# Output projection with layer norm: a third operand buffer and a last tile finished by halves; forgetting attention: a second score bank and a relocated warm-up product

A Trainium2 kernel in raw Bass, reviewed for correctness before it was run.

## The reference

~~~python
import jax, jax.numpy as jnp
from jax import lax
import numpy as np
D_MODEL = 1024
BATCH = 1
SEQ = 1024
DEPTH = 2
D_PLE = 256
N_MIXERS = 2
GDN_HEADS = 8
GDN_DK = 128
GDN_DV = 128
GDN_CONV = 4
GDN_CHUNK = 64
GDN_QK = GDN_HEADS * GDN_DK
GDN_V = GDN_HEADS * GDN_DV
GDN_IN = 2 * GDN_QK + 2 * GDN_V + 2 * GDN_HEADS
FOX_HEADS = 16
FOX_DH = 64
FOX_BLOCK = 128
FOX_W = FOX_HEADS * FOX_DH
FOX_IN = 4 * FOX_W + FOX_HEADS
N_GDN = (DEPTH + 1) // 2
N_FOX = DEPTH // 2
DN_ALPHA = (2 * DEPTH) ** 0.25
DN_BETA = (8 * DEPTH) ** -0.25
LN_EPS = 1e-5
RMS_EPS = 1e-6
kernel_name = 'hybrid_gdn_fox_deepnorm_ple'
F32 = jnp.float32
def layer_norm(x, g, b):
    xf = x.astype(F32)
    mu = jnp.mean(xf, -1, keepdims=True)
    var = jnp.mean(jnp.square(xf - mu), -1, keepdims=True)
    return ((xf - mu) * lax.rsqrt(var + LN_EPS) * g + b).astype(x.dtype)
def rms_norm(x, g):
    xf = x.astype(F32)
    return (xf * lax.rsqrt(jnp.mean(xf * xf, -1, keepdims=True) + RMS_EPS) * g).astype(x.dtype)
def l2_normalize(x):
    xf = x.astype(F32)
    return xf * lax.rsqrt(jnp.sum(xf * xf, -1, keepdims=True) + RMS_EPS)
def causal_depthwise_conv(x, w):
    K, C = w.shape
    return lax.conv_general_dilated(x, w[:, None, :].astype(x.dtype), window_strides=(1,),
                                    padding=[(K - 1, 0)], dimension_numbers=('NWC', 'WIO', 'NWC'),
                                    feature_group_count=C)
def gated_delta_rule(q, k, v, beta, g):
    B, S, H, dk = q.shape
    dv = v.shape[-1]
    C = GDN_CHUNK
    N = S // C
    def to_chunks(t):
        return t.astype(F32).reshape(B, N, C, H, *t.shape[3:]).swapaxes(2, 3)
    q = to_chunks(q) * (dk ** -0.5)
    k = to_chunks(k)
    v = to_chunks(v)
    beta = to_chunks(beta)
    g = jnp.cumsum(to_chunks(g), axis=-1)
    causal = jnp.tril(jnp.ones((C, C), bool))
    strict = jnp.tril(jnp.ones((C, C), bool), -1)
    decay = jnp.exp(jnp.where(causal, g[..., :, None] - g[..., None, :], -jnp.inf))
    kb = k * beta[..., None]
    L = jnp.where(strict, jnp.einsum('bnhid,bnhjd->bnhij', kb, k) * decay, 0.0)
    eye = jnp.eye(C, dtype=F32)
    rhs = jnp.concatenate([v * beta[..., None], kb * jnp.exp(g)[..., None]], axis=-1)
    sol = lax.linalg.triangular_solve(eye + L, rhs, left_side=True, lower=True, unit_diagonal=True)
    u, w = sol[..., :dv], sol[..., dv:]
    a_qk = jnp.where(causal, jnp.einsum('bnhid,bnhjd->bnhij', q, k) * decay, 0.0)
    q_dec = q * jnp.exp(g)[..., None]
    k_dec = k * jnp.exp(g[..., -1:] - g)[..., None]
    g_last = jnp.exp(g[..., -1])
    def step(state, xs):
        q_c, k_c, u_c, w_c, a_c, gl = xs
        v_new = u_c - jnp.einsum('bhcd,bhde->bhce', w_c, state)
        o_c = jnp.einsum('bhcd,bhde->bhce', q_c, state) + jnp.einsum('bhij,bhje->bhie', a_c, v_new)
        state = state * gl[..., None, None] + jnp.einsum('bhcd,bhce->bhde', k_c, v_new)
        return state, o_c
    xs = tuple(jnp.moveaxis(t, 1, 0) for t in (q_dec, k_dec, u, w, a_qk, g_last))
    s0 = jnp.zeros((B, H, dk, dv), F32)
    _, o = lax.scan(step, s0, xs)
    return o.transpose(1, 0, 3, 2, 4).reshape(B, S, H, dv)
def gdn_mixer(x, w_in, conv_w, a_log, dt_bias, norm_g, w_out):
    B, S, _ = x.shape
    h = x @ w_in
    qkv, z, b_raw, a_raw = jnp.split(h, [2 * GDN_QK + GDN_V, 2 * GDN_QK + 2 * GDN_V,
                                         2 * GDN_QK + 2 * GDN_V + GDN_HEADS], axis=-1)
    qkv = jax.nn.silu(causal_depthwise_conv(qkv, conv_w))
    q, k, v = jnp.split(qkv, [GDN_QK, 2 * GDN_QK], axis=-1)
    q = l2_normalize(q.reshape(B, S, GDN_HEADS, GDN_DK))
    k = l2_normalize(k.reshape(B, S, GDN_HEADS, GDN_DK))
    v = v.reshape(B, S, GDN_HEADS, GDN_DV)
    beta = jax.nn.sigmoid(b_raw.astype(F32))
    g = -jnp.exp(a_log.astype(F32)) * jax.nn.softplus(a_raw.astype(F32) + dt_bias.astype(F32))
    o = gated_delta_rule(q, k, v, beta, g)
    o = rms_norm(o, norm_g) * jax.nn.silu(z.reshape(B, S, GDN_HEADS, GDN_DV).astype(F32))
    return o.reshape(B, S, GDN_V).astype(x.dtype) @ w_out
def forgetting_attention(q, k, v, c):
    B, S, H, Dh = q.shape
    nb = S // FOX_BLOCK
    kf = k.astype(F32)
    vf = v.astype(F32)
    c_t = c.transpose(0, 2, 1)
    q_blocks = (q.astype(F32) * (Dh ** -0.5)).reshape(B, nb, FOX_BLOCK, H, Dh).transpose(1, 0, 3, 2, 4)
    c_blocks = c_t.reshape(B, H, nb, FOX_BLOCK).transpose(2, 0, 1, 3)
    key_pos = jnp.arange(S)
    def one_block(args):
        qb, cb, blk = args
        logits = jnp.einsum('bhtd,bshd->bhts', qb, kf) + cb[..., None] - c_t[:, :, None, :]
        q_pos = blk * FOX_BLOCK + jnp.arange(FOX_BLOCK)
        logits = jnp.where(key_pos[None, :] <= q_pos[:, None], logits, -jnp.inf)
        probs = jax.nn.softmax(logits, axis=-1)
        return jnp.einsum('bhts,bshd->bthd', probs, vf)
    o = lax.map(one_block, (q_blocks, c_blocks, jnp.arange(nb)))
    return o.transpose(1, 0, 2, 3, 4).reshape(B, S, H, Dh)
def fox_mixer(x, w_in, b_f, q_norm_g, k_norm_g, w_out):
    B, S, _ = x.shape
    h = x @ w_in
    q, k, v, z, f_raw = jnp.split(h, [FOX_W, 2 * FOX_W, 3 * FOX_W, 4 * FOX_W], axis=-1)
    q = rms_norm(q.reshape(B, S, FOX_HEADS, FOX_DH), q_norm_g)
    k = rms_norm(k.reshape(B, S, FOX_HEADS, FOX_DH), k_norm_g)
    v = v.reshape(B, S, FOX_HEADS, FOX_DH)
    log_f = jax.nn.log_sigmoid(f_raw.astype(F32) + b_f.astype(F32))
    c = jnp.cumsum(log_f, axis=1)
    o = forgetting_attention(q, k, v, c)
    o = o * jax.nn.silu(z.reshape(B, S, FOX_HEADS, FOX_DH).astype(F32))
    return o.reshape(B, S, FOX_W).astype(x.dtype) @ w_out
def setup_inputs(seed: int = 0) -> dict:
    key = jax.random.key(seed)
    ks = jax.random.split(key, 20)
    nrm = jax.random.normal
    x = nrm(ks[0], (BATCH, SEQ, D_MODEL), F32)
    p = nrm(ks[1], (DEPTH, BATCH, SEQ, D_PLE), F32)
    ln_g = 1.0 + 0.02 * nrm(ks[2], (DEPTH, D_MODEL), F32)
    ln_b = 0.02 * nrm(ks[3], (DEPTH, D_MODEL), F32)
    ple_w_gate = nrm(ks[4], (DEPTH, D_MODEL, D_MODEL), F32) * D_MODEL ** -0.5
    ple_w_proj = nrm(ks[5], (DEPTH, D_PLE, D_MODEL), F32) * D_PLE ** -0.5
    gdn_w_in = nrm(ks[6], (N_GDN, D_MODEL, GDN_IN), F32) * D_MODEL ** -0.5
    gdn_conv_w = nrm(ks[7], (N_GDN, GDN_CONV, 2 * GDN_QK + GDN_V), F32) * GDN_CONV ** -0.5
    gdn_a_log = jnp.log(jax.random.uniform(ks[8], (N_GDN, GDN_HEADS), F32, 1.0, 16.0))
    dt = jnp.exp(jax.random.uniform(ks[9], (N_GDN, GDN_HEADS), F32, np.log(1e-3), np.log(1e-1)))
    gdn_dt_bias = dt + jnp.log(-jnp.expm1(-dt))
    gdn_norm_g = 1.0 + 0.02 * nrm(ks[10], (N_GDN, GDN_DV), F32)
    gdn_w_out = nrm(ks[11], (N_GDN, GDN_V, D_MODEL), F32) * (GDN_V ** -0.5) * DN_BETA
    fox_w_in = nrm(ks[12], (N_FOX, D_MODEL, FOX_IN), F32) * D_MODEL ** -0.5
    fox_b_f = jax.random.uniform(ks[13], (N_FOX, FOX_HEADS), F32, 1.0, 5.0)
    fox_q_norm_g = 1.0 + 0.02 * nrm(ks[14], (N_FOX, FOX_DH), F32)
    fox_k_norm_g = 1.0 + 0.02 * nrm(ks[15], (N_FOX, FOX_DH), F32)
    fox_w_out = nrm(ks[16], (N_FOX, FOX_W, D_MODEL), F32) * (FOX_W ** -0.5) * DN_BETA
    return {'x': x, 'p': p, 'ln_g': ln_g, 'ln_b': ln_b, 'ple_w_gate': ple_w_gate,
            'ple_w_proj': ple_w_proj, 'gdn_w_in': gdn_w_in, 'gdn_conv_w': gdn_conv_w,
            'gdn_a_log': gdn_a_log, 'gdn_dt_bias': gdn_dt_bias, 'gdn_norm_g': gdn_norm_g,
            'gdn_w_out': gdn_w_out, 'fox_w_in': fox_w_in, 'fox_b_f': fox_b_f,
            'fox_q_norm_g': fox_q_norm_g, 'fox_k_norm_g': fox_k_norm_g, 'fox_w_out': fox_w_out}
def reference(x, p, ln_g, ln_b, ple_w_gate, ple_w_proj, gdn_w_in, gdn_conv_w, gdn_a_log,
              gdn_dt_bias, gdn_norm_g, gdn_w_out, fox_w_in, fox_b_f, fox_q_norm_g,
              fox_k_norm_g, fox_w_out):
    for i in range(DEPTH):
        j = i // N_MIXERS
        if i % N_MIXERS == 0:
            y = gdn_mixer(x, gdn_w_in[j], gdn_conv_w[j], gdn_a_log[j], gdn_dt_bias[j],
                          gdn_norm_g[j], gdn_w_out[j])
        else:
            y = fox_mixer(x, fox_w_in[j], fox_b_f[j], fox_q_norm_g[j], fox_k_norm_g[j],
                          fox_w_out[j])
        x = layer_norm(DN_ALPHA * x + y, ln_g[i], ln_b[i])
        gate = jax.nn.sigmoid((x @ ple_w_gate[i]).astype(F32))
        x = x + (gate * (p[i] @ ple_w_proj[i]).astype(F32)).astype(x.dtype)
    return x
_drawn_inputs = setup_inputs
def setup_inputs(seed=0):
    import zlib
    import numpy as np
    out = dict(_drawn_inputs(seed))
    spreads = {}
    factors = {'gdn_norm_g': 8.0, 'fox_q_norm_g': 8.0, 'fox_k_norm_g': 8.0}
    for name, (base, spread) in spreads.items():
        noise = np.random.default_rng([zlib.crc32(name.encode()), seed]).standard_normal(out[name].shape)
        drawn = base * np.exp(spread * noise) if base else spread * noise
        out[name] = __import__('jax').numpy.asarray(drawn.astype(out[name].dtype))
    for name, factor in factors.items():
        out[name] = (out[name] * factor).astype(out[name].dtype)
    return out
~~~

## The kernel before

This version passed the check below.

Parts that the change does not touch are left out, as marked.

~~~python
import numpy as np
from contextlib import ExitStack
import concourse.bass as bass
from concourse import mybir
F32 = mybir.dt.float32
F32R = mybir.dt.float32r
ALU = mybir.AluOpType
ACT = mybir.ActivationFunctionType
P = 128
D = 1024
T = 1024
KT = D // P
NT = T // P
HALF = 512
H = 8
DK = 128
TAPS = 4
BIG = 1e30
RMS_EPS = 1e-6
LN_EPS = 1e-5
ALPHA = float((2 * 2) ** 0.25)
LEVELS = 6
class Phase(ExitStack):
# ... lines 24 to 27 left out
    def sb(self, name, shape, dtype=F32):
        return self.enter_context(self.nc.sbuf_tensor(f"{self.name}_{name}", shape, dtype))
    def ps(self, name, shape):
        return self.enter_context(self.nc.psum_tensor(f"{self.name}_{name}", shape, F32))
    def sem(self, name):
        self.semaphores.append(self.nc.alloc_semaphore(f"{self.name}_{name}"))
        return self.semaphores[-1]
    def clear(self):
        self.nc.clear_and_free_semaphores(self.semaphores)
# ... lines 37 to 45 left out
class Step:
    def __init__(self, engine, own):
        self.engine, self.own, self.value = engine, own, {}
    def __call__(self, instruction, signal=None, ends=True):
        if not ends:
            return
# ... lines 52 to 84 left out
def transpose_input(nc, x, c, xh, xl, after):
    with Phase(nc, "in") as ph:
        sb, ps, sem = ph.sb, ph.ps, ph.sem
        TILES, BANKS = 4, 4
# ... lines 89 to 149 left out
STEPS = 8 * KT
AT_KK = 1
AT_QK = 2
AT_KEYS = 3
AT_FIRST = 8
AT_VALUES = 9
AT_LEVELS = 11
AT_CHUNKS = 29
AT_O_TAKE = 41
AT_SILU = 41
AT_Q_SUMS = 44
AT_Q_NORM = 48
AT_K_SQUARES = 49
AT_K_SUMS = 51
AT_O_SQUARES = 53
AT_K_NORM = 54
AT_DECAYS = 55
AT_O_SUMS = 61
AT_EXP = 60
AT_O_NORM = 63
AT_EG = 63
AT_GATES = 2
AT_GATES_TURNED = 6
AT_G_SUMS = 24
AT_G_ROWS = 28
def delta_net(nc, c, ring, ahead, after, xh, xl, gates, w_in, gate_bias, a_log_dram, conv_w, norm_g, g_rows_dram, qkvz_space, o_t):
    with Phase(nc, "gdn") as ph:
        sb, ps, sem = ph.sb, ph.ps, ph.sem
# ... lines 178 to 294 left out
        def _(pe):
            def project(it, s):
                u, k = s // KT, s % KT
                n, j, half = 8 * it + u, 4 * it + u // 2, u % 2
                if k == 0:
                    pe.wait_ge(w_low, j + 1)
                    if n >= 2:
                        pe.wait_ge(unit_taken, n - 1)
                out, ts = unit[n % 2][:], slice(half * HALF, (half + 1) * HALF)
                pe.matmul(out, w_hi[:, j % 2, k, :], xh[:, k, ts], start=(k == 0), stop=False)
# ... lines 305 to 308 left out
            def gate_work(s):
# ... lines 310 to 324 left out
                if s == AT_G_SUMS:
                    pe.wait_ge(g_made, 1)
                    g = work[5].rearrange("p c h -> p (c h)")
                    pe.matmul(w1[:, 0:NT * H], c["tri"][:], g, start=True, stop=True)
                    pe.matmul(w1[:, HALF:HALF + NT * H], c["ones"][:], g, start=True, stop=True).then_inc(g_summed, 1)
                if s == AT_G_ROWS:
                    pe.wait_ge(g_copied, 1)
                    pe.transpose(w2[0:NT * H, 0:P], gates["g"][:].rearrange("p c h -> p (c h)"),
                                 c["ident"][:]).then_inc(g_turned, 1)
            def keep_warm(s):
                if s < AT_FIRST:
                    return
                if s == AT_FIRST:
                    pe.wait_ge(unit_taken, 8 * H)
                pe.matmul(unit[s % 2][:], w_hi[:, 0, 0, :], xh[:, 0, 0:HALF], start=True, stop=True)
            def column_sums(outs, src, signal):
                for half, out in enumerate(outs):
                    ts = slice(half * HALF, (half + 1) * HALF)
                    mm = pe.matmul(out, c["ones"][:], src[:, ts], start=True, stop=True)
                mm.then_inc(signal, 1)
            def turn(out, src, signal, chunks):
                for n in chunks:
                    mm = pe.transpose(out[:, chunk(n)], src[:, chunk(n)], c["ident"][:])
                mm.then_inc(signal, 1)
            def head_work(p, s):
# ... lines 350 to 379 left out
                if 0 <= level < LEVELS:
                    for g in range(2):
# ... lines 382 to 391 left out
                        if what == 1:
                            pe.wait_ge(y_made, 12 * p + 2 * level + g + 1)
                            if level == 0:
                                pe.wait_ge(bv_made, p + 1)
# ... lines 396 to 408 left out
                if 0 <= n < NT and s >= AT_CHUNKS:
                    if what == 0:
                        pe.wait_ge(s_made, 9 * p + n + 1)
                        pe.wait_ge(q_decayed, p + 1)
                        pe.matmul(w2[:, 0:P], k[:, chunk(n)], state[:, n % 2], start=True, stop=True).then_inc(ks_made, 1)
                        pe.matmul(w0[:, chunk(n)], state[:, n % 2], q[:, chunk(n)], start=True, stop=False)
                    if what == 1:
# ... lines 416 to 419 left out
                    if what == 2:
                        pe.wait_ge(vn_made, NT * p + n + 1)
                        pe.matmul(w1[:, 0:P], k_rows[:, chunk(n)], v_new[:], start=True, stop=True).then_inc(ds_made, 1)
                        pe.matmul(w0[:, chunk(n)], v_new[:], att_t[:, chunk(n)], start=False, stop=True
                                  ).then_inc(o_made, 1)
# ... lines 425 to 443 left out
        def _(act):
# ... lines 445 to 492 left out
            def own_work(h, s):
# ... lines 494 to 504 left out
                if s in (AT_Q_SUMS, AT_K_SUMS):
                    act.wait_ge(summed, 2 * h + int(s == AT_K_SUMS) + 1)
                    kind = int(s == AT_K_SUMS)
                    root(squares, (w1[:, HALF:T], w0[:, 0:HALF]), norms, (DK, 1.0)[kind], (q_eps, eps)[kind][:, 0:1])
# ... lines 509 to 574 left out
        def _(dve):
# ... lines 576 to 605 left out
            def convolve(it, u, part):
                kind, half = u // 2, u % 2
                if part == 0:
                    dve.wait_ge(unit_taken, 8 * it + u + 1)
                src = raw[:, (3 * it + kind) % 2]
                out = qkvz[:, it % 2, kind, half * HALF:(half + 1) * HALF]
# ... lines 612 to 632 left out
            def head_work(p, s):
# ... lines 634 to 660 left out
                if 0 <= level < LEVELS:
                    for g in range(2):
                        four = slice(g * HALF, g * HALF + 256)
                        if what == 0:
                            dve.wait_ge(y_product, 12 * p + 2 * level + g + 1)
                            mask = c["level_mask"][:, level].unsqueeze(1).to_broadcast([P, 4, P // 2])
                            step(dve.tensor_tensor(y[:, g].rearrange("p (n t) -> p n t", n=4),
                                                   w2[:, four].rearrange("p (n t) -> p n t", n=4), mask, ALU.mult),
                                 y_made)
                        if what == 1:
                            dve.wait_ge(x_product, 12 * p + 2 * level + g + 1)
                            x = right_halves(inv_t[:, g * HALF:(g + 1) * HALF], level)
                            step(dve.tensor_tensor(x, x, as_blocks(w1[:, four], level), ALU.add), x_made)
                n, what = (s - AT_CHUNKS) // 3, (s - AT_CHUNKS) % 3
                if 0 <= n < NT and s >= AT_CHUNKS:
                    if what == 0:
                        dve.wait_ge(ks_made, NT * p + n + 1)
                        step(dve.scalar_tensor_tensor(rest[:], w2[:, 0:P], gates["neg_beta_eg"][:, n, p:p + 1],
                                                      v_rows[:, chunk(n)], ALU.mult, ALU.add), rest_made)
                    if what == 1:
                        dve.wait_ge(tr_made, NT * p + n + 1)
                        step(dve.tensor_copy(v_new[:], w2[:, HALF:HALF + P]), vn_made)
                    if what == 2:
                        dve.wait_ge(ds_made, NT * p + n + 1)
                        step(dve.scalar_tensor_tensor(state[:, (n + 1) % 2], state[:, n % 2],
                                                      gates["last"][:, n, p:p + 1], w1[:, 0:P], ALU.mult, ALU.add),
                             s_made)
            for it in range(H + 1):
# ... lines 689 to 693 left out
                    if it >= 1:
                        head_work(it - 1, s)
                    u, part = s // 8 - 1, (s % 8 - 1) // 2
                    if it < H and 0 <= u < 6 and s % 2 == 1:
                        convolve(it, u, part)
def mixer_out(nc, c, ring, ahead, after, o, turned, residual, w_out, ln_g, ln_b, w_hi, w_lo, x1, name):
    with Phase(nc, name) as ph:
        sb, ps, sem = ph.sb, ph.ps, ph.sem
        RAW, w_raw = 2, ring
        o_hi, o_lo = sb("o_hi", [P, 2, KT, P], F32R), sb("o_lo", [P, 2, KT, P], F32R)
        old = sb("old", [P, 2, D])
        mixed = sb("mixed", [P, 2, D])
        gain, shift = sb("gain", [P, D]), sb("shift", [P, D])
        stats, moments = sb("stats", [P, 2, 2, 6]), sb("moments", [P, 2, 2])
        rstd, eps = sb("rstd", [P, 2]), sb("eps", [P, 1])
        out = [ps(f"y{n}", [P, D]) for n in range(3)]
        flip = [ps(f"flip{n}", [P, HALF]) for n in range(2)]
        w_loaded = [sem(f"w_loaded{n}") for n in range(RAW)]
        x_loaded = [sem(f"x_loaded{n}") for n in range(2)]
        ln_loaded = sem("ln_loaded")
        act_step, dve_step, pool_step = sem("act_step"), sem("dve_step"), sem("pool_step")
        w_high, w_low, o_high, o_low = sem("w_high"), sem("w_low"), sem("o_high"), sem("o_low")
        flipped, y_made, mixed_made = sem("flipped"), sem("y_made"), sem("mixed_made")
        var_made, rstd_made, scaled, x_made = sem("var_made"), sem("rstd_made"), sem("scaled"), sem("x_made")
        eps_made = sem("eps_made")
        block = ph.enter_context(nc.Block())
        @block.sync
        def _(sp):
            def load_x(t):
                if t >= 2:
                    sp.wait_ge(mixed_made, t - 1)
                sp.dma_start(old[:, t % 2], residual[t * P:(t + 1) * P, :]).then_inc(x_loaded[t % 2], 16)
            for k in range(RAW, KT):
                sp.wait_ge(w_low, k - RAW + 1)
# ... lines 728 to 730 left out
            sp.dma_start(gain[:], ln_g.partition_broadcast(P)).then_inc(ln_loaded, 16)
            sp.dma_start(shift[:], ln_b.partition_broadcast(P)).then_inc(ln_loaded, 16)
            sp.wait_ge(w_low, KT)
            after.start(sp)
# ... lines 735 to 737 left out
        def _(pe):
            def flip_tile(t):
                for half in range(2):
                    n = 2 * t + half
                    if n >= 2:
                        pe.wait_ge(o_low, n - 1)
                    for j in range(4):
                        k = 4 * half + j
                        mm = pe.transpose(flip[half][:, j * P:(j + 1) * P], o[:, t, k * P:(k + 1) * P], c["ident"][:])
                    mm.then_inc(flipped, 1)
            def multiply(t, k):
                if k == 0 and t >= 3:
                    pe.wait_ge(mixed_made, t - 2)
                y = out[t % 3]
                for half in range(2):
                    cols = slice(half * HALF, (half + 1) * HALF)
                    pe.matmul(y[:, cols], o_hi[:, t % 2, k, :], w_hi[:, k, cols], start=(k == 0), stop=False)
                    pe.matmul(y[:, cols], o_hi[:, t % 2, k, :], w_lo[:, k, cols], start=False, stop=False)
                    mm = pe.matmul(y[:, cols], o_lo[:, t % 2, k, :], w_hi[:, k, cols], start=False,
                                   stop=(k == KT - 1))
                if k == KT - 1:
                    mm.then_inc(y_made, 1)
            if turned:
                flip_tile(0)
                flip_tile(1)
            pe.wait_ge(o_low, 2)
            for k in range(KT):
                pe.wait_ge(w_low, k + 1)
                multiply(0, k)
                if k == 0:
                    pe.wait_ge(o_low, 4)
                multiply(1, k)
                if turned and k == KT // 2:
                    flip_tile(2)
            for t in range(2, NT):
                pe.wait_ge(o_low, 2 * t + 2)
                for k in range(KT):
                    multiply(t, k)
                    if turned and k == KT // 2 and t + 1 < NT:
                        flip_tile(t + 1)
        def halves(t):
            for half in range(2):
                ks = slice(4 * half, 4 * half + 4)
                src = flip[half][:].rearrange("p (k t) -> p k t", k=4) if turned else o[:, ks, t * P:(t + 1) * P]
                yield 2 * t + half, ks, src
        @block.scalar
        def _(act):
            step = Step(act, act_step)
            def o_part(t):
                if t >= 2:
                    act.wait_ge(y_made, t - 1)
                for n, ks, src in halves(t):
                    if turned:
                        act.wait_ge(flipped, n + 1)
                    step(act.activation(o_hi[:, t % 2, ks], src, ACT.Copy), o_high)
            for k in range(KT):
                if k < 2:
                    o_part(k)
                    ahead.arrive(act)
                else:
                    act.wait_ge(w_loaded[k % RAW], 16 * (k // RAW))
                step(act.activation(w_hi[:, k], w_raw[:, k % RAW], ACT.Copy), w_high)
            act.wait_ge(eps_made, 1)
            nc.scalar.preload_act_table_set("natural_log_exp_and_others")
            for t in range(NT):
                if t + 2 < NT:
                    o_part(t + 2)
                act.wait_ge(var_made, t + 1)
                r = rstd[:, t % 2:t % 2 + 1]
                step(act.activation(r, moments[:, t % 2, 1:2], ACT.Ln, bias=eps[:, 0:1]))
                step(act.activation(r, r, ACT.Exp, scale=-0.5), rstd_made)
        @block.vector
        def _(dve):
            step = Step(dve, dve_step)
            step(dve.memset(eps[:], LN_EPS), eps_made)
            def o_part(t):
                for n, ks, src in halves(t):
                    dve.wait_ge(o_high, n + 1)
                    step(dve.tensor_tensor(o_lo[:, t % 2, ks], src, o_hi[:, t % 2, ks].bitcast(F32),
                                           ALU.subtract), o_low)
            for k in range(KT):
                if k < 2:
                    o_part(k)
                dve.wait_ge(w_high, k + 1)
                step(dve.tensor_tensor(w_lo[:, k], w_raw[:, k % RAW], w_hi[:, k].bitcast(F32), ALU.subtract), w_low)
            for t in range(NT):
                b = t % 2
                dve.wait_ge(x_loaded[b], 16 * (t // 2 + 1))
                dve.wait_ge(y_made, t + 1)
                if t >= 2:
                    dve.wait_ge(x_made, t - 1)
                step(dve.scalar_tensor_tensor(mixed[:, b], old[:, b], ALPHA, out[t % 3][:], ALU.mult, ALU.add),
                     mixed_made)
                for half in range(2):
                    step(dve.bn_stats(stats[:, b, half], mixed[:, b, half * HALF:(half + 1) * HALF]))
                step(dve.bn_aggr(moments[:, b], stats[:, b]), var_made)
                if t + 2 < NT:
                    o_part(t + 2)
                dve.wait_ge(rstd_made, t + 1)
                step(dve.tensor_scalar(mixed[:, b], mixed[:, b], moments[:, b, 0:1], rstd[:, b:b + 1],
                                       ALU.subtract, ALU.mult))
                if t == 0:
                    dve.wait_ge(ln_loaded, 32)
                step(dve.tensor_tensor(mixed[:, b], mixed[:, b], gain[:], ALU.mult), scaled)
        @block.gpsimd
        def _(pool):
            step = Step(pool, pool_step)
            pool.wait_ge(ln_loaded, 32)
            for t in range(NT):
                pool.wait_ge(scaled, t + 1)
                step(pool.tensor_tensor(x1[:, t], mixed[:, t % 2], shift[:], ALU.add), x_made)
def gated_embedding(nc, c, ring, ahead, after, x1, p_emb, w_gate, w_proj, out_dram, xh, xl, stored, name):
    KP = p_emb.shape[1] // P
    with Phase(nc, name) as ph:
        sb, ps, sem = ph.sb, ph.ps, ph.sem
        RAW, KW = 2, KP + KT
        w_raw = ring
        w_hi, w_lo = sb("w_hi", [P, KW, D], F32R), sb("w_lo", [P, KW, D], F32R)
        p_hi, p_lo = sb("p_hi", [P, KP, P], F32R), sb("p_lo", [P, KP, P], F32R)
        a_hi, a_lo = sb("a_hi", [P, 2, KT, P], F32R), sb("a_lo", [P, 2, KT, P], F32R)
        p_tile = sb("p_tile", [P, 2, KP * P])
        tanh = sb("tanh", [P, HALF])
        flip = [ps(f"flip{n}", [P, HALF]) for n in range(2)]
        gate = [ps(f"gate{n}", [P, D]) for n in range(2)]
        proj = ps("proj", [P, D])
        w_loaded = [sem(f"w_loaded{n}") for n in range(RAW)]
        p_loaded = [sem(f"p_loaded{n}") for n in range(2)]
# ... lines 865 to 869 left out
        block = ph.enter_context(nc.Block())
        last = xh is None
        def two(kind, t):
            return [(kind, t, 0), (kind, t, 1)]
        pieces = two("x1", 0) + two("x1", 1) + [("p", 0, 0)] + [("p", 1, 0)] + two("x1", 2)
        for t in range(2, NT):
            pieces += (two("x2", t - 2) if not last else []) + [("p", t, 0)]
            pieces += two("x1", t + 1) if t + 1 < NT else []
        if not last:
            pieces += two("x2", NT - 2) + two("x2", NT - 1)
        order = {piece: n for n, piece in enumerate(pieces)}
# ... lines 881 to 893 left out
        def _(sp):
            def load_w(k):
                sp.wait_ge(w_low, k - RAW + 1)
                src = w_proj[k * P:(k + 1) * P, :] if k < KP else w_gate[(k - KP) * P:(k - KP + 1) * P, :]
                sp.dma_start(w_raw[:, k % RAW], src).then_inc(w_loaded[k % RAW], 16)
            def load_p(t):
                sp.dma_start(p_tile[:, t % 2], p_emb[t * P:(t + 1) * P, :]).then_inc(p_loaded[t % 2], 16)
# ... lines 901 to 915 left out
        def _(pe):
# ... lines 917 to 927 left out
            def flip_both(kind, t):
                if kind == "x1" or not last:
                    flip_piece((kind, t, 0))
                    flip_piece((kind, t, 1))
            def multiply(out, hi, lo, k, first, end):
                for half in range(2):
                    cols = slice(half * HALF, (half + 1) * HALF)
# ... lines 935 to 1036 left out
        def _(dve):
# ... lines 1038 to 1045 left out
            def low_parts(kind, t):
                if kind == "x1" or not last:
                    low_part((kind, t, 0))
                    low_part((kind, t, 1))
            def add(t, half):
                dve.wait_ge(proj_made, t + 1)
                cols = slice(half * HALF, (half + 1) * HALF)
# ... lines 1053 to 1086 left out
FH = 16
DH = 64
PAIRS = FH // 2
WIDTH = FH * DH
def value_blocks(ring):
    return ring[:].rearrange("p b (half n) -> p (b half) n", half=2)
def fox_values(nc, c, ring, ahead, after, xh, xl, w_in, b_f, c_rows, values, gate_z):
    with Phase(nc, "fv") as ph:
        sb, ps, sem = ph.sb, ph.ps, ph.sem
        RAW, PANELS = 4, 4
# ... lines 1097 to 1113 left out
        F = NT * FH
# ... lines 1115 to 1133 left out
        def _(pe):
            def multiply(n, t, k):
                ts, b = slice(t * P, (t + 1) * P), n % 2
                if k == 0 and n >= 1:
# ... lines 1138 to 1225 left out
        def _(dve):
# ... lines 1227 to 1245 left out
            dve.wait_ge(c_summed, 1)
            step(dve.tensor_scalar(work[4][:], small_bank, -1.0, None, ALU.mult), c_ready)
            for m in range(3 * KT, PANELS * KT):
                low(m)
F_STEPS = 32
AT_SUMS = 1
AT_Q_SQUARES = 20
AT_ITEMS = 7
ITEMS = 2 * NT
LAG_TURN, LAG_OUT = 2, 3
def fox_attention(nc, c, ring, ahead, after, xh, xl, w_in, q_gain, k_gain, c_rows, values, gate_z):
    with Phase(nc, "fa") as ph:
        sb, ps, sem = ph.sb, ph.ps, ph.sem
        w_raw = column_blocks(ring)
        w_hi, w_lo = sb("w_hi", [P, 2, KT, P], F32R), sb("w_lo", [P, 2, KT, P], F32R)
        qk = sb("qk", [P, 2, 2, T])
        root = sb("root", [P, 2, T])
        decay = sb("decay", [P, 2, T])
        probs = sb("probs", [P, 3, T])
        probs_t = sb("probs_t", [P, 2, T])
        halves = sb("halves", [P, P])
        ident_b, mask_b = sb("ident_b", [P, P], BF16), sb("mask_b", [P, P], BF16)
        gains = sb("gains", [P, 2])
        top, total, share = sb("top", [P, 4]), sb("total", [P, 4]), sb("share", [P, 4])
        eps = sb("eps", [P, 1])
        unit = [ps(f"unit{n}", [P, HALF]) for n in range(2)]
        scores, turned = ps("scores", [P, T]), ps("turned", [P, T])
        result, spare = ps("result", [P, HALF]), ps("spare", [P, HALF])
        w_loaded = [sem(f"w_loaded{n}") for n in range(2)]
        d_loaded = [sem(f"d_loaded{n}") for n in range(2)]
        small = sem("small")
        act_step, dve_step, pool_step = sem("act_step"), sem("dve_step"), sem("pool_step")
        ready = sem("constants")
        w_high, w_low, unit_made, unit_taken = sem("w_high"), sem("w_low"), sem("unit_made"), sem("unit_taken")
        squared, summed, normed = sem("squared"), sem("summed"), sem("normed")
        roots = sem("roots")
        scored, biased, topped, exped = sem("scored"), sem("biased"), sem("topped"), sem("exped")
        flipped, flip_a, flip_d, result_made, result_used = (
            sem("flipped"), sem("flip_a"), sem("flip_d"), sem("result_made"), sem("result_used"))
        block = ph.enter_context(nc.Block())
        def items_of(step):
            lo, hi = step - AT_ITEMS, step - AT_ITEMS + 1
            span, n = F_STEPS - AT_ITEMS, ITEMS + LAG_OUT
            if lo < 0:
                return range(0)
            return range(lo * n // span, hi * n // span)
        def by_scalar(m):
            return m // ITEMS * NT + sum(item(n)[1] >= NT // 2 for n in range(m % ITEMS))
        def item(n):
            return n % 2, (n // 2, NT - 1 - n // 2)[n % 2]
        def columns(j):
            pair, kind = j // 2, j % 2
            return slice(kind * WIDTH + pair * P, kind * WIDTH + (pair + 1) * P)
        def blocks(i):
            return slice(0, (i + 1) * P)
        @block.sync
        def _(sp):
# ... lines 1303 to 1306 left out
            for n, g in enumerate((q_gain, k_gain)):
                for head in range(2):
                    sp.dma_start(gains[head * DH:(head + 1) * DH, n:n + 1], g.rearrange("(p n) -> p n", n=1)
                                 ).then_inc(small, 16)
            for it in range(PAIRS + 1):
                if it >= 1:
                    for head in range(2):
                        p = it - 1
                        if p:
                            sp.wait_ge(biased, ITEMS * p)
                        rows = c_rows.rearrange("(t h) s -> h t s", h=FH)[2 * p + head]
                        sp.dma_start(decay[:, head].rearrange("p (t s) -> p t s", t=NT), rows.partition_broadcast(P)
                                     ).then_inc(d_loaded[head], 16)
                        if it < PAIRS and 2 * it + head + 2 < 2 * PAIRS:
                            load(2 * it + head + 2)
                else:
                    load(2)
                    load(3)
            sp.wait_ge(w_low, 2 * PAIRS)
            after.start(sp)
        @block.gpsimd
        def _(pool):
            step = Step(pool, pool_step)
            step(pool.memset(eps[:], RMS_EPS))
            step(pool.memset(halves[:], 0.0))
            step(pool.memset(halves[0:DH, 0:DH], 1.0))
            step(pool.memset(halves[DH:P, DH:P], 1.0))
            step(pool.memset(mask_b[:], 0.0))
            step(pool.affine_select(out=mask_b[:], in_=mask_b[:], compare_op=ALU.is_ge, fill=-BIG, base=0,
                                    pattern=[[-1, P]], channel_multiplier=1))
            step(pool.tensor_copy(ident_b[:], c["ident"][:]), ready)
            for j in range(2 * PAIRS):
                pool.wait_ge(w_high, j + 1)
                step(pool.tensor_tensor(w_lo[:, j % 2], w_raw[:, j % 2], w_hi[:, j % 2].bitcast(F32),
                                        ALU.subtract), w_low)
        @block.tensor
        def _(pe):
            def project(it, s):
                u, k = s // KT, s % KT
                n, j, half = 4 * it + u, 2 * it + u // 2, u % 2
                if k == 0:
                    pe.wait_ge(w_low, j + 1)
                    if n >= 2:
                        pe.wait_ge(unit_taken, n - 1)
                out, ts = unit[n % 2][:], slice(half * HALF, (half + 1) * HALF)
                pe.matmul(out, w_hi[:, j % 2, k, :], xh[:, k, ts], start=(k == 0), stop=False)
                pe.matmul(out, w_hi[:, j % 2, k, :], xl[:, k, ts], start=False, stop=False)
                mm = pe.matmul(out, w_lo[:, j % 2, k, :], xh[:, k, ts], start=False, stop=(k == KT - 1))
                if k == KT - 1:
                    mm.then_inc(unit_made, 1)
            def score(p, n):
                head, i = item(n)
                m = ITEMS * p + n
                if n == 0:
                    pe.wait_ge(normed, p + 1)
                if m:
                    pe.wait_ge(biased, m)
                rows = slice(head * DH, (head + 1) * DH)
                q, k = qk[rows, p % 2, 0, i * P:(i + 1) * P], qk[rows, p % 2, 1]
                width = (i + 1) * P
                for at in range(0, width, HALF):
                    end = min(width, at + HALF)
                    pe.matmul(scores[:, at:end], q, k[:, at:end], start=True, stop=(end < width))
                pe.matmul(scores[:, width - P:width], ident_b[:], mask_b[:], start=False, stop=True
                          ).then_inc(scored, 1)
            def turn(p, n):
                i, m = item(n)[1], ITEMS * p + n
                pe.wait_ge(exped, m + 1)
                if m:
                    pe.wait_ge(flip_d, m)
                if by_scalar(m):
                    pe.wait_ge(flip_a, by_scalar(m))
                for b in range(i + 1):
                    mm = pe.transpose(turned[:, b * P:(b + 1) * P], probs[:, m % 3, b * P:(b + 1) * P], c["ident"][:])
                mm.then_inc(flipped, 1)
            def weigh(p, n):
                (head, i), m = item(n), ITEMS * p + n
                pe.wait_ge(flip_d, m + 1)
                if by_scalar(m + 1):
                    pe.wait_ge(flip_a, by_scalar(m + 1))
                if m:
                    pe.wait_ge(result_used, m)
                col = (2 * p + head) * DH
                for b in range(i + 1):
                    mm = pe.matmul(result[:, 0:DH], probs_t[:, m % 2, b * P:(b + 1) * P], values[:, b, col:col + DH],
                                   start=(b == 0), stop=(b == i))
                mm.then_inc(result_made, 1)
            def keep_warm(it):
                if it == PAIRS:
                    pe.matmul(spare[:], w_hi[:, 0, 0, :], xh[:, 0, 0:HALF], start=True, stop=True)
            pe.wait_ge(ready, 1)
            for it in range(PAIRS + 1):
                p = it - 1
                for s in range(F_STEPS):
                    if it < PAIRS:
                        project(it, s)
                    if p < 0:
                        continue
                    if s == AT_SUMS:
                        for kind in range(2):
                            pe.wait_ge(squared, 2 * p + kind + 1)
                            if kind == 0 and p:
                                pe.wait_ge(biased, ITEMS * p)
                            if kind == 1 and p:
                                pe.wait_ge(flip_d, ITEMS * p)
                                pe.wait_ge(flip_a, by_scalar(ITEMS * p))
                            out = (scores, turned)[kind]
                            for half in range(2):
                                ts = slice(half * HALF, (half + 1) * HALF)
                                mm = pe.matmul(out[:, ts], halves[:], root[:, kind, ts], start=True, stop=True)
                            mm.then_inc(summed, 1)
                    for e in items_of(s):
                        if e < ITEMS:
                            score(p, e)
                            keep_warm(it)
                        if 0 <= e - LAG_TURN < ITEMS:
                            turn(p, e - LAG_TURN)
                            keep_warm(it)
                        if 0 <= e - LAG_OUT < ITEMS:
                            weigh(p, e - LAG_OUT)
        @block.scalar
        def _(act):
# ... lines 1429 to 1444 left out
            for it in range(PAIRS + 1):
                p = it - 1
                for s in range(F_STEPS):
# ... lines 1448 to 1464 left out
                    for e in items_of(s):
# ... lines 1466 to 1471 left out
                        n = e - LAG_TURN
                        if 0 <= n < ITEMS:
                            m, i = ITEMS * p + n, item(n)[1]
                            act.wait_ge(flipped, m + 1)
                            if m >= 2:
                                act.wait_ge(result_made, m - 1)
                            if i >= NT // 2:
                                step(act.activation(probs_t[:, m % 2, 0:HALF], turned[:, 0:HALF], ACT.Copy), flip_a)
                if it < PAIRS:
                    take_unit(it, 3)
                    step(act.activation(root[:, 1], qk[:, it % 2, 1], ACT.Square), squared)
        @block.vector
        def _(dve):
            step = Step(dve, dve_step)
            dve.wait_ge(small, 64)
            step(dve.tensor_scalar(gains[:, 0:1], gains[:, 0:1], DH ** -0.5, None, ALU.mult))
            for it in range(1, PAIRS + 1):
                p = it - 1
                for s in range(F_STEPS):
                    if s == AT_SUMS:
                        for kind in range(2):
                            dve.wait_ge(roots, 2 * p + kind + 1)
                            step(dve.scalar_tensor_tensor(qk[:, p % 2, kind], qk[:, p % 2, kind], gains[:, kind:kind + 1],
                                                          root[:, kind], ALU.mult, ALU.mult), normed if kind else None)
                    for e in items_of(s):
                        if e < ITEMS:
                            (head, i), m = item(e), ITEMS * p + e
                            if e < 2:
                                dve.wait_ge(d_loaded[head], 16 * (p + 1))
                            dve.wait_ge(scored, m + 1)
                            if m >= 3:
                                dve.wait_ge(flipped, m - 2)
                            peak = top[:, m % 4:m % 4 + 1]
                            step(dve.tensor_tensor_reduce(probs[:, m % 3, blocks(i)], scores[:, blocks(i)],
                                                          decay[:, head, blocks(i)], 1.0, -3e38, ALU.add, ALU.max,
                                                          peak), biased)
                            step(dve.tensor_scalar(peak, peak, -1.0, None, ALU.mult), topped)
                        n = e - LAG_TURN
                        if 0 <= n < ITEMS:
                            m, i = ITEMS * p + n, item(n)[1]
                            dve.wait_ge(flipped, m + 1)
                            if m >= 2:
                                dve.wait_ge(result_made, m - 1)
                            at = HALF if i >= NT // 2 else 0
                            there = slice(at, (i + 1) * P)
                            step(dve.tensor_copy(probs_t[:, m % 2, there], turned[:, there]), flip_d)
                        n = e - LAG_OUT
                        if 0 <= n < ITEMS:
                            (head, i), m = item(n), ITEMS * p + n
                            sums, inverse = total[:, m % 4:m % 4 + 1], share[:, m % 4:m % 4 + 1]
                            dve.wait_ge(exped, m + 1)
# ... lines 1523 to 1525 left out
                            z = gate_z[:, i, col:col + DH]
                            step(dve.scalar_tensor_tensor(z, result[:, 0:DH], inverse, z, ALU.mult, ALU.mult),
                                 result_used)
def build_program(nc, a, out):
    g_rows = nc.dram_tensor("g_rows_scratch", (NT * H, P), F32, kind="Internal").ap()
    c_rows = nc.dram_tensor("c_rows_scratch", (NT * FH, P), F32, kind="Internal").ap()
    x2 = nc.dram_tensor("x2_scratch", (T, D), F32, kind="Internal").ap()
    with ExitStack() as ctx:
        x2_stored = ctx.enter_context(nc.semaphore("x2_stored"))
        output_stored = ctx.enter_context(nc.semaphore("output_stored"))
        sb = lambda n, s, d=F32: ctx.enter_context(nc.sbuf_tensor(n, s, d))
# ... lines 1537 to 1541 left out
        def ahead(name, loads):
            return Ahead(ctx.enter_context(nc.semaphore(f"{name}_ahead")), loads)
# ... lines 1544 to 1554 left out
        with ExitStack() as gdn:
            sb1 = lambda n, s, d=F32: gdn.enter_context(nc.sbuf_tensor(n, s, d))
            o_t = sb1("o_t", [P, H, T])
            with ExitStack() as masks:
                sb2 = lambda n, s, d=F32: masks.enter_context(nc.sbuf_tensor(n, s, d))
# ... lines 1560 to 1571 left out
        with ExitStack() as fox:
            gate_z = fox.enter_context(nc.sbuf_tensor("gate_z", [P, NT, WIDTH], F32))
# ... lines 1574 to 1580 left out
_INS = ["x", "p", "ln_g", "ln_b", "ple_w_gate", "ple_w_proj", "gdn_w_in", "gdn_conv_w", "gdn_a_log", "gdn_dt_bias",
        "gdn_norm_g", "gdn_w_out", "fox_w_in", "fox_b_f", "fox_q_norm_g", "fox_k_norm_g", "fox_w_out"]
def kernel(**inputs):
# ... lines 1584 to 1589 left out
    for name in _INS:
        a = _np.ascontiguousarray(inputs[name])
        arrays[f"in_{name}_dram"] = a
        args[name] = nc.dram_tensor(f"in_{name}_dram", a.shape, _mybir.dt.from_np(a.dtype), kind="ExternalInput").ap()
    out = nc.dram_tensor("out_0_dram", (1, T, D), F32, kind="ExternalOutput").ap()
# ... lines 1595 to 1598 left out
~~~

## The change

In `mixer_out` the split operand `o_hi`/`o_lo` gets three slots, so tile 2 is prepared before the normalisation loop and later tiles run further ahead. The last tile's product is computed one half at a time, so the vector engine can mix and take statistics of the first half while the second is multiplied. The vector engine also adds the last tile's shift itself. In `fox_attention` short rows of scores go to their own PSUM bank, the one the warm-up product used, so a score product can start while the previous item is still being biased; the warm-up product moves to a projection bank that is free by then.

~~~diff
--- before.py
+++ after.py
@@ -699,9 +699,10 @@
 def mixer_out(nc, c, ring, ahead, after, o, turned, residual, w_out, ln_g, ln_b, w_hi, w_lo, x1, name):
     with Phase(nc, name) as ph:
         sb, ps, sem = ph.sb, ph.ps, ph.sem
         RAW, w_raw = 2, ring
-        o_hi, o_lo = sb("o_hi", [P, 2, KT, P], F32R), sb("o_lo", [P, 2, KT, P], F32R)
+        OB = 3
+        o_hi, o_lo = sb("o_hi", [P, OB, KT, P], F32R), sb("o_lo", [P, OB, KT, P], F32R)
         old = sb("old", [P, 2, D])
         mixed = sb("mixed", [P, 2, D])
         gain, shift = sb("gain", [P, D]), sb("shift", [P, D])
         stats, moments = sb("stats", [P, 2, 2, 6]), sb("moments", [P, 2, 2])
@@ -714,9 +715,9 @@
         act_step, dve_step, pool_step = sem("act_step"), sem("dve_step"), sem("pool_step")
         w_high, w_low, o_high, o_low = sem("w_high"), sem("w_low"), sem("o_high"), sem("o_low")
         flipped, y_made, mixed_made = sem("flipped"), sem("y_made"), sem("mixed_made")
         var_made, rstd_made, scaled, x_made = sem("var_made"), sem("rstd_made"), sem("scaled"), sem("x_made")
-        eps_made = sem("eps_made")
+        eps_made, half_made = sem("eps_made"), sem("half_made")
         block = ph.enter_context(nc.Block())
         @block.sync
         def _(sp):
             def load_x(t):
@@ -744,20 +745,20 @@
                     for j in range(4):
                         k = 4 * half + j
                         mm = pe.transpose(flip[half][:, j * P:(j + 1) * P], o[:, t, k * P:(k + 1) * P], c["ident"][:])
                     mm.then_inc(flipped, 1)
-            def multiply(t, k):
+            def multiply(t, k, halves=(0, 1)):
                 if k == 0 and t >= 3:
                     pe.wait_ge(mixed_made, t - 2)
                 y = out[t % 3]
-                for half in range(2):
+                for half in halves:
                     cols = slice(half * HALF, (half + 1) * HALF)
-                    pe.matmul(y[:, cols], o_hi[:, t % 2, k, :], w_hi[:, k, cols], start=(k == 0), stop=False)
-                    pe.matmul(y[:, cols], o_hi[:, t % 2, k, :], w_lo[:, k, cols], start=False, stop=False)
-                    mm = pe.matmul(y[:, cols], o_lo[:, t % 2, k, :], w_hi[:, k, cols], start=False,
+                    pe.matmul(y[:, cols], o_hi[:, t % OB, k, :], w_hi[:, k, cols], start=(k == 0), stop=False)
+                    pe.matmul(y[:, cols], o_hi[:, t % OB, k, :], w_lo[:, k, cols], start=False, stop=False)
+                    mm = pe.matmul(y[:, cols], o_lo[:, t % OB, k, :], w_hi[:, k, cols], start=False,
                                    stop=(k == KT - 1))
                 if k == KT - 1:
-                    mm.then_inc(y_made, 1)
+                    mm.then_inc(y_made if half else half_made, 1)
             if turned:
                 flip_tile(0)
                 flip_tile(1)
             pe.wait_ge(o_low, 2)
@@ -770,8 +771,13 @@
                 if turned and k == KT // 2:
                     flip_tile(2)
             for t in range(2, NT):
                 pe.wait_ge(o_low, 2 * t + 2)
+                if t == NT - 1:
+                    for half in range(2):
+                        for k in range(KT):
+                            multiply(t, k, (half,))
+                    break
                 for k in range(KT):
                     multiply(t, k)
                     if turned and k == KT // 2 and t + 1 < NT:
                         flip_tile(t + 1)
@@ -783,25 +789,26 @@
         @block.scalar
         def _(act):
             step = Step(act, act_step)
             def o_part(t):
-                if t >= 2:
-                    act.wait_ge(y_made, t - 1)
+                if t >= OB:
+                    act.wait_ge(y_made, t - OB + 1)
                 for n, ks, src in halves(t):
                     if turned:
                         act.wait_ge(flipped, n + 1)
-                    step(act.activation(o_hi[:, t % 2, ks], src, ACT.Copy), o_high)
+                    step(act.activation(o_hi[:, t % OB, ks], src, ACT.Copy), o_high)
             for k in range(KT):
                 if k < 2:
                     o_part(k)
                     ahead.arrive(act)
                 else:
                     act.wait_ge(w_loaded[k % RAW], 16 * (k // RAW))
                 step(act.activation(w_hi[:, k], w_raw[:, k % RAW], ACT.Copy), w_high)
+            o_part(2)
             act.wait_ge(eps_made, 1)
             nc.scalar.preload_act_table_set("natural_log_exp_and_others")
             for t in range(NT):
-                if t + 2 < NT:
+                if t and t + 2 < NT:
                     o_part(t + 2)
                 act.wait_ge(var_made, t + 1)
                 r = rstd[:, t % 2:t % 2 + 1]
                 step(act.activation(r, moments[:, t % 2, 1:2], ACT.Ln, bias=eps[:, 0:1]))
@@ -812,39 +819,45 @@
             step(dve.memset(eps[:], LN_EPS), eps_made)
             def o_part(t):
                 for n, ks, src in halves(t):
                     dve.wait_ge(o_high, n + 1)
-                    step(dve.tensor_tensor(o_lo[:, t % 2, ks], src, o_hi[:, t % 2, ks].bitcast(F32),
+                    step(dve.tensor_tensor(o_lo[:, t % OB, ks], src, o_hi[:, t % OB, ks].bitcast(F32),
                                            ALU.subtract), o_low)
             for k in range(KT):
                 if k < 2:
                     o_part(k)
                 dve.wait_ge(w_high, k + 1)
                 step(dve.tensor_tensor(w_lo[:, k], w_raw[:, k % RAW], w_hi[:, k].bitcast(F32), ALU.subtract), w_low)
+            o_part(2)
             for t in range(NT):
                 b = t % 2
                 dve.wait_ge(x_loaded[b], 16 * (t // 2 + 1))
-                dve.wait_ge(y_made, t + 1)
                 if t >= 2:
                     dve.wait_ge(x_made, t - 1)
-                step(dve.scalar_tensor_tensor(mixed[:, b], old[:, b], ALPHA, out[t % 3][:], ALU.mult, ALU.add),
-                     mixed_made)
                 for half in range(2):
-                    step(dve.bn_stats(stats[:, b, half], mixed[:, b, half * HALF:(half + 1) * HALF]))
+                    cols = slice(half * HALF, (half + 1) * HALF)
+                    if half == 0 and t == NT - 1:
+                        dve.wait_ge(half_made, 1)
+                    else:
+                        dve.wait_ge(y_made, t + 1)
+                    step(dve.scalar_tensor_tensor(mixed[:, b, cols], old[:, b, cols], ALPHA, out[t % 3][:, cols],
+                                                  ALU.mult, ALU.add), mixed_made if half else None)
+                    step(dve.bn_stats(stats[:, b, half], mixed[:, b, cols]))
                 step(dve.bn_aggr(moments[:, b], stats[:, b]), var_made)
-                if t + 2 < NT:
+                if t and t + 2 < NT:
                     o_part(t + 2)
                 dve.wait_ge(rstd_made, t + 1)
                 step(dve.tensor_scalar(mixed[:, b], mixed[:, b], moments[:, b, 0:1], rstd[:, b:b + 1],
                                        ALU.subtract, ALU.mult))
                 if t == 0:
                     dve.wait_ge(ln_loaded, 32)
                 step(dve.tensor_tensor(mixed[:, b], mixed[:, b], gain[:], ALU.mult), scaled)
+            step(dve.tensor_tensor(x1[:, NT - 1], mixed[:, b], shift[:], ALU.add))
         @block.gpsimd
         def _(pool):
             step = Step(pool, pool_step)
             pool.wait_ge(ln_loaded, 32)
-            for t in range(NT):
+            for t in range(NT - 1):
                 pool.wait_ge(scaled, t + 1)
                 step(pool.tensor_tensor(x1[:, t], mixed[:, t % 2], shift[:], ALU.add), x_made)
 def gated_embedding(nc, c, ring, ahead, after, x1, p_emb, w_gate, w_proj, out_dram, xh, xl, stored, name):
     KP = p_emb.shape[1] // P
@@ -1269,9 +1282,9 @@
         top, total, share = sb("top", [P, 4]), sb("total", [P, 4]), sb("share", [P, 4])
         eps = sb("eps", [P, 1])
         unit = [ps(f"unit{n}", [P, HALF]) for n in range(2)]
         scores, turned = ps("scores", [P, T]), ps("turned", [P, T])
-        result, spare = ps("result", [P, HALF]), ps("spare", [P, HALF])
+        result, short_scores = ps("result", [P, HALF]), ps("short_scores", [P, HALF])
         w_loaded = [sem(f"w_loaded{n}") for n in range(2)]
         d_loaded = [sem(f"d_loaded{n}") for n in range(2)]
         small = sem("small")
         act_step, dve_step, pool_step = sem("act_step"), sem("dve_step"), sem("pool_step")
@@ -1288,8 +1301,10 @@
             span, n = F_STEPS - AT_ITEMS, ITEMS + LAG_OUT
             if lo < 0:
                 return range(0)
             return range(lo * n // span, hi * n // span)
+        def place(n):
+            return scores if item(n % ITEMS)[1] >= NT // 2 else short_scores
         def by_scalar(m):
             return m // ITEMS * NT + sum(item(n)[1] >= NT // 2 for n in range(m % ITEMS))
         def item(n):
             return n % 2, (n // 2, NT - 1 - n // 2)[n % 2]
@@ -1358,17 +1373,17 @@
                 head, i = item(n)
                 m = ITEMS * p + n
                 if n == 0:
                     pe.wait_ge(normed, p + 1)
-                if m:
-                    pe.wait_ge(biased, m)
+                if m >= 2:
+                    pe.wait_ge(biased, m - int(place(n) is not place(n - 1)))
                 rows = slice(head * DH, (head + 1) * DH)
                 q, k = qk[rows, p % 2, 0, i * P:(i + 1) * P], qk[rows, p % 2, 1]
                 width = (i + 1) * P
                 for at in range(0, width, HALF):
                     end = min(width, at + HALF)
-                    pe.matmul(scores[:, at:end], q, k[:, at:end], start=True, stop=(end < width))
-                pe.matmul(scores[:, width - P:width], ident_b[:], mask_b[:], start=False, stop=True
+                    pe.matmul(place(n)[:, at:end], q, k[:, at:end], start=True, stop=(end < width))
+                pe.matmul(place(n)[:, width - P:width], ident_b[:], mask_b[:], start=False, stop=True
                           ).then_inc(scored, 1)
             def turn(p, n):
                 i, m = item(n)[1], ITEMS * p + n
                 pe.wait_ge(exped, m + 1)
@@ -1392,9 +1407,10 @@
                                    start=(b == 0), stop=(b == i))
                 mm.then_inc(result_made, 1)
             def keep_warm(it):
                 if it == PAIRS:
-                    pe.matmul(spare[:], w_hi[:, 0, 0, :], xh[:, 0, 0:HALF], start=True, stop=True)
+                    pe.wait_ge(unit_taken, 4 * PAIRS)
+                    pe.matmul(unit[0][:], w_hi[:, 0, 0, :], xh[:, 0, 0:HALF], start=True, stop=True)
             pe.wait_ge(ready, 1)
             for it in range(PAIRS + 1):
                 p = it - 1
                 for s in range(F_STEPS):
@@ -1501,9 +1517,9 @@
                             dve.wait_ge(scored, m + 1)
                             if m >= 3:
                                 dve.wait_ge(flipped, m - 2)
                             peak = top[:, m % 4:m % 4 + 1]
-                            step(dve.tensor_tensor_reduce(probs[:, m % 3, blocks(i)], scores[:, blocks(i)],
+                            step(dve.tensor_tensor_reduce(probs[:, m % 3, blocks(i)], place(e)[:, blocks(i)],
                                                           decay[:, head, blocks(i)], 1.0, -3e38, ALU.add, ALU.max,
                                                           peak), biased)
                             step(dve.tensor_scalar(peak, peak, -1.0, None, ALU.mult), topped)
                         n = e - LAG_TURN
~~~

## The check

The check is the build for the chip, then a run in the instruction-level simulator with its race detector on. The run must end, and the outputs must be finite and agree with the reference within bounds. The ways it can end:

A. it passes
B. a data race: two accesses to the same memory (SBUF, PSUM or DRAM) that nothing orders, a PSUM bank conflict among them
C. a semaphore race: a wait that different increments can meet, or an increment or clear that is not ordered with a wait and can change what the wait sees
D. deadlock or hang: instructions wait on each other for ever, whether the build finds the cycle, the simulator stops, or the run times out
E. NaN or inf turns up in an output or on the way
F. wrong values: finite, but they differ from the reference by more than the check allows
G. a read of memory that was never written or still holds another tile's data, or an access out of bounds
H. the build refuses the kernel: no space, an operand or instruction that the hardware rules do not allow, or a check of the builder such as low-precision accumulation
I. the chip stops the program with an error

## The review, before the run

**Score banks (most reordered).**
- `place(n)` gives i ≥ 4 to `scores` and the rest to `short_scores`. Over n = 0..15, i is 0,7,1,6,2,5,3,4,4,3,5,2,6,1,7,0, so the banks run S L S L S L S L L S L S L S L S.
- The wait is `biased, m - int(place(n) is not place(n - 1))`. Where the bank changes, the last user is item m-2 or older, and `biased >= m-1` covers items 0..m-2.
- At n = 8 the bank repeats, so the wait is m. At n = 0, `place(-1)` resolves through `n % ITEMS` to item 15, also short, so the wait is again the full m.
- Items 0 and 1 of pair 0 take no `biased` wait and use different banks. The sums left in `scores` were read by ScalarE before `roots`, then `normed`, which PE awaits at n = 0.
- For later pairs the sums still wait `biased, ITEMS * p`, which covers both banks.
- The widest short item is i = 3, 512 columns, exactly `[P, HALF]`. The reader uses `place(e)` with the same rule.
- `probs` still waits `flipped, m - 2`. PE issues turn(m-3) in slot m-1, before score(m), so the looser score wait closes no cycle.

**Warm-up in `unit[0]`.**
- There are 4 units for each of 8 pairs, so `unit_taken` ends at 32 = `4 * PAIRS`. `project` waits n-1 on the same count, which confirms one increment per unit.
- The last take is `take_unit(it, 3)` at it = 7, before the square that PE awaits through `squared` at the next pass. No deadlock follows, and nothing reads `unit[0]` afterwards.
- PSUM totals 2+2+2+1+1 = 8 banks.

**Three slots of `o_hi`/`o_lo`.**
- ScalarE waits `y_made, t - OB + 1` = t-2, so tile t-3 is multiplied before its slot is overwritten. VectorE inherits that order through `o_high`.
- VectorE's earlier read of the `o_hi` slot precedes PE's wait on `o_low`.
- `o_part(2)` needs no wait, because slot 2 is fresh. It is called once early, and `if t and t + 2 < NT` then covers tiles 3..7 on both engines, so `o_low` reaches 16.
- When `turned`, ScalarE's early `o_part(2)` needs `flipped` 6. PE produces it at k = 4 of the first loop, needing only `w_low` 5 and `o_low` 4, both earlier in the other engines' programs.
- In general `o_part(t+2)` needs the flip made inside tile t+1. That tile needs VectorE's `o_part(t+1)` from iteration t-1, or the early call, and `mixed_made` t-1. No cycle appears.
- The flip banks still wait `o_low, n - 1`.

**Last tile by halves.**
- Seven tiles plus the second half of tile 7 give `y_made` 8. `half_made` gets one increment and one wait.
- `half` after the loop selects the right semaphore. The halves lie in separate banks, so VectorE reads one while PE writes the other.
- Both halves pass `mixed_made` 5 before overwriting `out[1]`.
- `mixed_made` rises only after the second half. The first half's `Step` precedes it, so `old` and `out` are released only when wholly read.

**`x1` and `x_made`.**
- Pool now makes 7 increments; VectorE's greatest wait is 6.
- After the loop b = 1, and tile 5's Pool read of that slot was awaited. `shift` is covered by `ln_loaded, 32` at t = 0.
- VectorE writes `x1[:, 7]` and Pool at most `x1[:, 6]`. The block's end separates both from the next phase.

**Space.** The two operands grow by 8 KiB per partition together. By shapes, `gated_embedding` holds about 102 KiB of its own. This phase now holds about 48 KiB beside a 32 KiB `o_t` or `gate_z`, and its weights come in as arguments. It stays below the phase that already fitted.

**Numerics.** The order of sums is unchanged, and `bn_stats` sees the same two halves.

**Least trust.** The hidden ScalarE lines of `fox_attention`: a read of `scores` there beyond the root step, or a different count in `take_unit`, would matter. The visible waits contradict both.

A 90%, B 4%, C 1%, D 2%, E 0.5%, F 1%, G 0.5%, H 1%, I 0%.

Forecast: A

## The result

The version passed the check.

## Which parts matter

Each of these was run through the same check:

- the change without its part at lines 752 to 788 (from `for half in range(2):`) of the kernel before: failed with a data race ("RaceCondition: Single-core race (core 0) / WRITE(m0_o_hi) without proper synchronization with prior op READ(m0_o_hi) which is PE instruction #3598, but this WRITE is only synchronized with PE instructions through #3587. / Prior Instruction I-8545 :  PE Matmult out=[dt.float32@m0_y2_set+512:[[1024, 128], [1, 512]]] in=[dt.float32r@part_lo_set+1536:[[8192, 128], [1, 512]], dt.float32r@m0_o_hi_set+128:[[3072, 128], [1, 128]]] start_tensor_calc=False stop_tensor_calc=False tile_size=(128, 128) tile_position=(0, 0) ")

## Why

The deepest change is the third slot of `o_hi` and `o_lo`. ScalarE writes `o_hi[:, t % OB, ks]` after `act.wait_ge(y_made, t - OB + 1)`. With `OB = 3` this asks for t-2 finished tiles, so tile t-3 has been multiplied. PE reads `o_hi[:, t % OB, k, :]`, so tile t-3 is the last reader of that slot. VectorE writes `o_lo` only after `o_high`, so it inherits the order.

The run with a part left out decides how much the shared index matters. The part reaches from PE's half loop to ScalarE's wait. Without it, PE reads `t % 2` again and ScalarE waits for `y_made` t-1, while both writers keep `t % OB`.

The reported read takes `m0_o_hi_set+128`, which is slot 0 and k = 1. It writes `m0_y2_set+512`, the second half of `out[2]`. Tiles 2 and 5 use `out[2]`, and under `t % 2` only tile 2 reads slot 0. After tile 0, slot 0 is written for tiles 3 and 6, and tile 6 would wait for five finished tiles, so the writer is tile 3. It waited for `y_made` 2, which covers tiles 0 and 1 only.

The numbers agree if PE's count takes in matmuls alone. This matmul is the eleventh of tile 2: six at k = 0, three for the first half at k = 1, then two. The report's #3598 minus #3587 is 11, so the order ends at tile 1's last matmul. Even ScalarE's older, stricter wait did not help, because PE was reading another tile's slot. Had no race been reported, tile 2 would have been multiplied with tile 0's operand, or with tile 3's where that write came first (not run).

The same part holds the only increment of `half_made`, for which VectorE waits on the last tile. Without it that wait could never be met; the race was reported first, so this was not run by itself.

In the full version `mm.then_inc(y_made if half else half_made, 1)` gives `half_made` one increment. It gives `y_made` eight, seven from whole tiles and one from the last second half. Each half of `out` is one 2 KiB bank, so VectorE reads one bank while PE writes the other. `mixed_made` rises only after the second half is mixed, so `out` and `old` are not released early. Each half still sums over k in the same order.

Pool now makes seven `x_made` increments, and VectorE's greatest wait is 6. VectorE writes `x1[:, NT - 1]`, which Pool no longer touches.

For the scores, `pe.wait_ge(biased, m - int(place(n) is not place(n - 1)))` relaxes the wait only when the bank changes. In that case the bank's last user is item m-2 or older. Items 7 and 8 both have i = 4 and share `scores`, so there the full count m applies. A relaxation by one everywhere would let item 8 overwrite scores that item 7's reduction may still be reading (not run). At n = 0 of later pairs the sums' wait `biased, ITEMS * p` already covers the whole previous pair.

The warm-up product writes `unit[0]` after `unit_taken` 32, which is four units for each of eight pairs.

One run was shown with a part removed. It does not test the relaxed score wait, the moved warm-up, the early `o_part(2)` or the shifted `x1` write separately; these rest on reading the code. The omitted lines, among them `take_unit` and most of `Step`, are confirmed only by the pass.

## On a chip

The page "PSUM — Partial Sum Buffer" of the Trainium skill says that two engines on one bank and quadrant at once raise an error on the chip; the code keeps the mixed half and the multiplied half in different banks, but no chip run is shown. Nothing shown tells whether the longer lead, the halved last tile or the second score bank saves time, or whether the moved warm-up product keeps the tensor engine's clock up.

## The review in hindsight

The forecast was right. The deciding steps were the slot count, "so tile t-3 is multiplied before its slot is overwritten", and the list of banks for n = 0..15, which shows that the relaxed wait falls back to the full count where the bank repeats at n = 8.

One step was thinner than it should have been. The sentence about tile t-3 was right, but that it protects the slot rests on PE reading with the same modulus as the writers. The review never quoted `o_hi[:, t % OB, k, :]` to show this, and the run with a part left out failed at exactly that point. The line is in the change, and it settles the matter.

The review also leaned on `place(-1)` resolving to item 15 at n = 0. For later pairs the `biased, ITEMS * p` wait before the sums already covers that case, as its own next bullet but one says, so nothing hangs on it.

## What to carry to other kernels

When a buffer gains a slot, list every writer and every reader and check that all of them use the new modulus before trusting the wait. In the run shown, a wait for one more finished tile than the new code asks for still raced, because the reader's index stayed at two slots. Decode the offsets of a race report into slot, k and half: here they single out one tile, and with the instruction numbers they show which completed matmul the wait reached.
